# A change to a kernel

A Trainium2 kernel in raw Bass. Each change is traced through the code before it is run; then its result is given, and at the end why.

## The inputs

From the reference program:

~~~python
D_MODEL = 1024
BATCH = 1
SEQ = 256
DEPTH = 1
GRID_W = 64
CTX_LEN = 256
EPS = 1e-6
GLA_HEADS = 4
GLA_DK = 64
GLA_DV = 128
GLA_QK = GLA_HEADS * GLA_DK
GLA_V = GLA_HEADS * GLA_DV
GLA_RANK = 16
GLA_GATE_NORM = 16.0
GLA_CHUNK = 16
SSD_HEADDIM = 64
SSD_INNER = 512
SSD_HEADS = SSD_INNER // SSD_HEADDIM
SSD_GROUPS = 2
SSD_HEADS_PER_GROUP = SSD_HEADS // SSD_GROUPS
SSD_STATE = 128
SSD_CHUNK = 128
SSD_CONV_DIM = SSD_INNER + 2 * SSD_GROUPS * SSD_STATE
SSD_CONV_K = 3
MIX_WIDTH = GLA_V + SSD_INNER
IN_SPLITS = (GLA_QK, GLA_QK, GLA_V, GLA_V, GLA_RANK, SSD_INNER, SSD_CONV_DIM, SSD_HEADS)
IN_DIM = sum(IN_SPLITS)
IN_OFFSETS = tuple(int(o) for o in np.cumsum(IN_SPLITS)[:-1])
N_EXPERTS = 32
TOP_K = 4
D_FF = 1024
SWIGLU_LIMIT = 7.0
SWIGLU_ALPHA = 1.702
MOE_BLOCK = 256
kernel_name = "hybrid_gla_ssd_moe_prefix_dit"
~~~

The reference program's inputs, by name, type and shape:

~~~text
x: float32 [1, 256, 1024]
c: float32 [1, 1024]
ctx: float32 [1, 256, 1024]
c_ctx: float32 [1024]
w_mod: float32 [1, 1024, 6144]
b_mod: float32 [1, 6144]
norm1: float32 [1, 1024]
w_in: float32 [1, 1024, 3096]
gla_w_gk_up: float32 [1, 2, 16, 256]
gla_b_gk: float32 [1, 2, 256]
gla_norm: float32 [1, 128]
ssd_conv_w: float32 [1, 3, 3, 1024]
ssd_conv_b: float32 [1, 1024]
ssd_dt_bias: float32 [1, 2, 8]
ssd_A_log: float32 [1, 2, 8]
ssd_D: float32 [1, 8]
ssd_norm: float32 [1, 512]
w_out: float32 [1, 1024, 1024]
norm2: float32 [1, 1024]
w_router: float32 [1, 1024, 32]
b_router: float32 [1, 32]
w_gate_up: float32 [1, 32, 1024, 2048]
b_gate_up: float32 [1, 32, 2048]
w_down: float32 [1, 32, 1024, 1024]
b_down: float32 [1, 32, 1024]
final_norm: float32 [1024]
~~~

## The kernel

This version passes the check below. Parts that the changes do not touch are left out, as marked.

~~~python
from contextlib import ExitStack
import concourse.bass as bass
from concourse import mybir
F32 = mybir.dt.float32
I32 = mybir.dt.int32
ALU = mybir.AluOpType
ACT = mybir.ActivationFunctionType
AX = mybir.AxisListType
P = 128
D = 1024
KC = D // P
T = 256
TX = 256
NT = T // P
EPS = 1e-6
GH, DK, DV = 4, 64, 128
RANK = 16
GATE_NORM = 16.0
BLK = 64
NB = T // BLK
NPT = P // BLK
KNEAR, KV = NPT * P, NPT * (P + T)
CLAMP = 40.0
SH, HP, SG, NS = 8, 64, 2, 128
HPG = SH // SG
SI = SH * HP
GRID = 64
ROWS = T // GRID
NE = 32
FF = 1024
SLOTS = 64
NJ = NE + 15
FEW = 4
LIMIT, ALPHA = 7.0, 1.702
UNIT = 2048
N_SMALL = 9
NSLOT = 12
FSLOT = 10
N_MOD1, N_IN, N_MOD2, N_OUT = 8, 12, 16, 4
N_FRONT = N_MOD1 + N_IN + N_MOD2 + N_OUT
SPAN = 384
def bc(ap, shape):
    return ap.to_broadcast(shape)
def last_jobs(nc, S, step, total, nblk, incl, last, ones):
    V = nc.vector
    TS, STT = V.tensor_scalar, V.scalar_tensor_tensor
    step(TS(nblk, total, SLOTS + 0.5, 1.0, ALU.is_gt, ALU.add))
    for b in range(2, T // SLOTS):
        step.settle()
        step(STT(out=nblk, in0=total, scalar=b * SLOTS + 0.5, in1=nblk, op0=ALU.is_gt, op1=ALU.add))
    step.settle()
    step(V.tensor_tensor_scan(incl, bc(ones[:, 0:1], [P, NE]), nblk, 0.0, ALU.mult, ALU.add))
    step.settle()
    TS(last, incl, -1.0, None, ALU.add).then_inc(S["last_jobs"], 1)
def job_tables(nc, S, step, nblk, incl, job_no, w, JE, JQ, ints):
    V = nc.vector
    TT, TS = V.tensor_tensor, V.tensor_scalar
# ... lines 58 to 60 left out
    step.settle()
    step(V.tensor_reduce(JE, w, AX.X, ALU.add))
    step.settle()
    step(TT(w, w, row(nblk), ALU.mult))
    step.settle()
    step(V.tensor_reduce(JQ, w, AX.X, ALU.add))
    step.settle()
    step(TT(JQ, job_no[:, 0:n], JQ, ALU.subtract))
    step.settle()
    step(TS(JQ, JQ, float(T // SLOTS - 1), None, ALU.min))
    step.settle()
    step(V.tensor_copy(ints[:, 0:n], JE))
    step.settle()
    V.tensor_copy(ints[:, n:2 * n], JQ).then_inc(S["job_tables"], 1)
def layer_kernel(nc, A, out):
    with ExitStack() as ctx:
        def sb(name, cols, parts=P, dt=F32):
            return ctx.enter_context(nc.sbuf_tensor(name, [parts, cols], dt))[:]
        def sem(name):
            return ctx.enter_context(nc.semaphore(name))
        ring = sb("ring", NSLOT * UNIT)
        bank = [ctx.enter_context(nc.psum_tensor(f"bank{i}", [P, 512], F32))[:] for i in range(8)]
        def slot(i):
            return ring[:, i * UNIT:(i + 1) * UNIT]
        conv = ring[:, FSLOT * UNIT:].rearrange("p (m t) -> p m t", m=8)
        o_sb = ring[:, FSLOT * UNIT:FSLOT * UNIT + 1024]
        y_acc = ring[:, FSLOT * UNIT + 1024:FSLOT * UNIT + 2048]
        hA = sb("hA", 4096)
        hT = hA.rearrange("p (k t) -> p k t", k=KC)
        xs_tm = hA[:, 0:2048].rearrange("p (t c) -> p t c", t=4)
        xdt = hA[:, 2048:4096].rearrange("p (t d c) -> p t d c", t=2, d=2)
        brows = hA[0:NE, 0:3072]
        cB = sb("cB", 4096)
        xbc = cB.rearrange("p (m t) -> p m t", m=8)
        xw = cB[:, 0:2048].rearrange("p (t d c) -> p t d c", t=2, d=2)
        cbm = cB[:, 2048:2048 + 4 * SPAN].rearrange("p (d g c) -> p d g c", d=2, g=2)
        b_tm = cB[:, 3584:4096].rearrange("p (t g s) -> p t g s", t=2, g=2)
        mixT = cB[:, 0:2048].rearrange("p (k t) -> p k t", k=KC)
        h2 = cB[:, 2048:4096].rearrange("p (t c) -> p t c", t=NT)
        dB = sb("dB", 2048)
        k_fm = dB[:, 0:1024].rearrange("p (c t) -> p c t", c=2)
        q_fm = dB[:, 1024:1536].rearrange("p (c t) -> p c t", c=2)
        gk_fm = dB[0:RANK, 1536:2048]
        dt_fm = dB[64:64 + SH, 1536:2048]
        n2row = dB[:, 0:1024]
        fnrow = dB[:, 1024:2048]
        fB = sb("fB", 4096)
        vgz = fB[:, 0:3072].rearrange("p (t c) -> p t c", t=2)
        vx = fB[:, 3072:4096].rearrange("p (t c) -> p t c", t=2)
        h2T = fB[:, 0:2048].rearrange("p (k t) -> p k t", k=KC)
        gB = sb("gB", 4 * 2 * 257 + 2 * 1536)
        pre = gB[:, 0:2056].rearrange("p (n s t) -> p n s t", n=4, s=2)
        kv = [gB[:, 2056 + KV * i:2056 + KV * (i + 1)] for i in range(4)]
        soft = gB[:, 2056:2056 + 2048].rearrange("p (n t) -> p n t", n=4)
        sq = [gB[:, 512 * i:512 * (i + 1)] for i in range(KC)]
        rstd1 = gB[:, 4096:4608]
        sqout = gB[:, 4096:5120]
        g1b, sh2b, w2b, g2b = (gB[:, 1024 * i:1024 * (i + 1)] for i in range(4))
        pB = sb("pB", 2560)
        ld = pB[:, 0:2048].rearrange("p (n t) -> p n t", n=4)
        pt = pB[:, 0:4 * SPAN].rearrange("p (d e c) -> p d e c", d=2, e=2)
        seg = [pB[:, SPAN * i:SPAN * (i + 1)] for i in range(4)]
        x_tm = pB[:, 0:2048].rearrange("p (t c) -> p t c", t=2)
        qv = [sb(f"qv{i}", 256) for i in range(2)]
        kx = [sb(f"kx{i}", 256) for i in range(2)]
        qd_ = sb("qd", 512)
        qd = [qd_[:, 0:T], qd_[:, T:2 * T], dB[:, 1536:1536 + T], dB[:, 1536 + T:2048]]
        kxT = sb("kxT", 256)
        gS = sb("gS", 256).rearrange("p (d v) -> p d v", d=2)
        sS = sb("sS", 1024).rearrange("p (d c) -> p d c", d=2)
        mask = [sb(f"mask{d}", SPAN) for d in range(2)]
        upper, ones, lower = mask[0][:, 0:P], mask[0][:, P:2 * P], mask[1][:, 0:P]
        s_upper, s_lower, ident = sb("s_upper", P), sb("s_lower", P), sb("ident", P)
        slot_no = sb("slot_no", 2 * SLOTS)
        part_no = sb("part_no", SLOTS)
        cs = sb("cs", KC * 32).rearrange("p (k c) -> p k c", k=KC)
        c_in = sb("c_in", KC * 2).rearrange("p (k c) -> p k c", k=KC)
        modrow = sb("modrow", 1024).rearrange("p (r c) -> p r c", r=2)
        modrow1 = pB[:, 2048:2560]
        modc = sb("modc", 32).rearrange("p (g c) -> p g c", g=16)
        bmodT, n1T = sb("bmodT", 16), sb("n1T", KC)
        bgk = sb("bgk", 4)
        wup = dB[0:RANK, 1024:1536].rearrange("r (d c) -> r d c", d=2)
        wgk = pB[:, 0:KC * RANK].rearrange("p (k c) -> p k c", k=KC)
        wdt = cB[:, 4096 - KC * SH:].rearrange("p (k c) -> p k c", k=KC)
        convw = sb("convw", 72).rearrange("p (m j) -> p m j", m=8)
        convb = sb("convb", 8)
        gnrow, snrow = sb("gnrow", DV), pB[:, 2048:2560]
        d_row, dtb, negA = sb("d_row", SH), sb("dtb", 16), sb("negA", 16)
        dtb3, negA3 = (v.rearrange("p (d h) -> p d h", d=2) for v in (dtb, negA))
# ... lines 151 to 156 left out
        stat = sb("stat", 32)
        wr = gS.rearrange("p d v -> p (d v)").rearrange("p (k e) -> p k e", k=KC)
        brrow = sb("brrow", NE)
        lg = fB[:, 3776:3840].rearrange("p (t e) -> p t e", t=2)
        top8 = fB[:, 3840:3856].rearrange("p (t e) -> p t e", t=2)
        rt = [kxT[:, 64 * i:64 * i + 64].rearrange("p (t e) -> p t e", t=2) for i in range(4)]
        RT, GT = (qv[1][:, P * i:P * i + 2 * (NE + 1)].rearrange("p (t j) -> p t j", t=2) for i in range(2))
        JE, JQ = kx[0][:, 0:NJ + 1], kx[0][:, P:P + NJ + 1]
        ints = sb("ints", 2 * (NJ + 1) + NE, dt=I32)
        int_e = lambda j: ints[0:1, bass.ds(j, 1)]
        int_q = lambda j: ints[0:1, bass.ds(j + NJ + 1, 1)]
        int_last = lambda e: ints[0:1, bass.ds(e + 2 * (NJ + 1), 1)]
        cnt = fB[:, 3856:3952].rearrange("p (i e) -> p i e", i=3)
        S_j = fB[:, 2048:2176].rearrange("p (t s) -> p t s", t=2)
        SG_j = fB[:, 2176:2432].rearrange("p (t s) -> p t s", t=2)
        SGT = fB[:, 2432:2688].rearrange("p (t c) -> p t c", t=2)
        xg = fB[:, 2688:3200].rearrange("p (k s) -> p k s", k=KC)
        gm = fB[:, 3200:3712]
        sig = sS.rearrange("p d c -> p (d c)")[:, 0:512]
        act = sS.rearrange("p d c -> p (d c)")[:, 512:1024]
        actT = modrow.rearrange("p r c -> p (r c)")[:, 0:512].rearrange("p (q c) -> p q c", q=4)
        ysb = modrow.rearrange("p r c -> p (r c)")[:, 512:1024]
        job_sel = fB[0:NE, 3712:3776]
        jobs_w = fB[:, 0:(NJ + 1) * NE].rearrange("p (i e) -> p i e", e=NE)
        slot_q = cB[:, 0:2 * T]
        job_no = cB[:, 2 * T:2 * T + NJ + 1]
        loaded = [sem(f"slot{i}_loaded") for i in range(NSLOT)]
        names = """ones_ready zeroed consts cT_in xT_in norm_in small_in sn_in mr late_in
        cs_ready sq_ready sq_summed rinv_ready rstd_ready xh_ready mod1_used row1_ready modc_ready hl_ready hx_ready
        fm_done fm_evac gate_done gate_read soft_arg soft_ready conv_ready conv_act
        dtT_ready tm_done tm_evac dt_ready dt_exp dt_sp negA_ready misc_filled misc_read
        kvarg_ready exp_ready kvmul_ready score_done pt_ready o_done o_copied
        mod2_scaled mod2_used modsum_ready
        eac_ready xw_ready rb_done arg_ready segexp_ready segm_ready ydiag_done
        silu_ready gla_sq gst gsq yz_ready ssd_sq sst ssq mix_ready
        op_done op_read xnew_ready nsq nst h2_ready log_done ex_ready ex_done sel_made rank_done
        last_jobs job_tables slots_ready s_ready gather_done xg_ready sel_ready sel_used gm_ready up_read sig_ready
        act_ready actT_done actT_ready sg_ready sgt_done sgt_ready y_ready scat_done moe_used moe_done
        fsq fst out_ready stored dve act pool""".split()
        S = {n: sem(n) for n in names}
        class Steps:
            def __init__(self, eng, sm):
                self.eng, self.sm, self.n = eng, sm, 0
            def __call__(self, ins):
                self.n += 1
                ins.then_inc(self.sm, 1)
            def settle(self):
                self.eng.wait_ge(self.sm, self.n)
        MISC = (bank[2], bank[7])
        M_MODT, M_CB, M_B = 0, 1, 3
        M_ACOL = 4
        M_ROWS = (11, 12, 13, 14, 29, 30, 31, 32)
        M_GLA = (5, 7, 9, 15)
        M_X = 17
        X_ORDER = (2, 3, 0, 1)
        M_ST = 21
        M_YOFF = 23
        M_MIXT = (27, 28, 33, 34)
        M_H2T = 35
        def in_item_bank(i):
            return bank[3 + i % 2]
        def op_bank(r):
            return bank[(3, 4, 1, 0)[r]]
        def rb_bank(i):
            return bank[(3, 4, 1, 0)[i % 4]]
        FM = [("gk", 0, True)] + [("xbc", m, m < 6) for m in range(8)] + [("k", 0, True), ("k", 1, True),
                                                                       ("q", 0, False), ("q", 1, False)]
        TM = [("dt", 0, 0), ("v", 0, 0), ("v", 0, 1), ("v", 1, 0), ("v", 1, 1),
              ("g", 0, 0), ("g", 1, 0), ("z", 0, 0), ("z", 1, 0)]
        U_IN = N_MOD1
        U_MOD2 = U_IN + N_IN
        U_OUT = U_MOD2 + N_MOD2
        def consumed(u):
            if u < U_IN:
                return S["mod1_used"], u + 1
            if u < U_IN + 6:
                return S["fm_done"], 2 * (u - U_IN) + 3
            if u < U_MOD2:
                return S["tm_done"], (3, 5, 6, 7, 8, 9)[u - U_IN - 6]
            if u < U_OUT:
                r, k = divmod(u - U_MOD2, KC)
                return (S["mod2_used"], (KC - 1) * r + k) if k else (S["misc_filled"], M_ROWS[4 * r + 3] + 1)
            return S["op_done"], 4 if u < U_OUT + 2 else 8
        def front_slot(u):
            return slot(u % FSLOT)
        def await_unit(eng, u):
            eng.wait_ge(loaded[u % FSLOT], 16 * (u // FSLOT + 1))
        GU = A["w_gate_up"].rearrange("e (k p) f -> e k p f", p=P)
        DN = A["w_down"].rearrange("e (i k p) f -> e i p k f", p=P, k=2)
        block = ctx.enter_context(nc.Block())
        @block.sync
        def _(sp):
            sp.dma_start(c_in, A["c2"].rearrange("k p c -> p k c")).then_inc(S["cT_in"], 16)
            def front_unit(u):
                if u >= FSLOT:
# ... lines 252 to 260 left out
                else:
                    i = u - U_OUT
                    src = A["w_out"][2 * i * P:2 * (i + 1) * P, :].rearrange("(k p) n -> p k n", p=P)
                    dst = dst.rearrange("p (k n) -> p k n", k=2)
                sp.dma_start(dst, src).then_inc(loaded[u % FSLOT], 16)
            sp.dma_start(hT[:, :, 0:T], A["xT"].rearrange("k p t -> p k t")).then_inc(S["xT_in"], 16)
            sp.dma_start(hT[:, :, T:T + TX], A["ctxT"].rearrange("k p t -> p k t")).then_inc(S["xT_in"], 16)
            for u in range(N_FRONT):
                front_unit(u)
            def expert_unit(i, gate_up, down):
                dst = slot(i)
                if i < KC:
                    sp.dma_start(dst, gate_up[i]).then_inc(loaded[i], 16)
                else:
                    sp.dma_start(dst.rearrange("p (k n) -> p k n", k=2), down[i - KC]).then_inc(loaded[i], 16)
            for i in range(NSLOT):
                if i < FSLOT:
                    sp.wait_ge(*consumed(N_FRONT - FSLOT + i))
                else:
                    sp.wait_ge(S["mix_ready"], 2)
                expert_unit(i, GU[0], DN[0])
            def dyn(e):
                return (GU[bass.ds(e, 1)].rearrange("e k p f -> (e k) p f"),
                        DN[bass.ds(e, 1)].rearrange("e i p k f -> (e i) p k f"))
# ... lines 285 to 294 left out
            sp.wait_ge(S["stored"], 16 * NT)
        @block.gpsimd
        def _(pool):
            step = Steps(pool, S["pool"])
            small = [(bgk, A["bgk"]), (wup, A["wup"]),
                     (convw, A["convw"]), (convb, A["convb"]),
# ... lines 301 to 304 left out
            assert len(small) == N_SMALL
            nc.gpsimd.memset(cs, 0.0).then_inc(S["zeroed"], 1)
            nc.gpsimd.memset(mask[0], 1.0).then_inc(S["ones_ready"], 1)
            pool.dma_start(bmodT, A["bmodT"]).then_inc(S["norm_in"], 16)
            pool.dma_start(n1T, A["n1T"]).then_inc(S["norm_in"], 16)
            pool.dma_start(wgk, A["wgk"].rearrange("k p c -> p k c")).then_inc(S["norm_in"], 16)
            pool.dma_start(wdt, A["wdt"].rearrange("k p c -> p k c")).then_inc(S["norm_in"], 16)
            pool.wait_ge(S["ones_ready"], 1)
            step(nc.gpsimd.memset(mask[1], 1.0))
            step(nc.gpsimd.memset(ident, 0.0))
            step(nc.gpsimd.iota(
                slot_no.rearrange("p (a s) -> p a s", a=2), [[0, 2], [1, SLOTS]], base=0, channel_multiplier=0,
                allow_small_or_imprecise_dtypes=True))
            step(nc.gpsimd.iota(part_no, [[0, SLOTS]], base=0, channel_multiplier=1,
                                allow_small_or_imprecise_dtypes=True))
            step.settle()
            for d, sgn in ((0, 1), (1, -1)):
                for b in (0, 2):
                    v = mask[d][:, b * P:(b + 1) * P]
                    step(nc.gpsimd.affine_select(out=v, in_=v, compare_op=ALU.is_ge, fill=0.0, base=0,
                                                 pattern=[[sgn, P]], channel_multiplier=-sgn))
            step(nc.gpsimd.affine_select(out=ident, in_=ident, compare_op=ALU.not_equal, fill=1.0, base=0,
                                         pattern=[[-1, P]], channel_multiplier=1))
            step(nc.gpsimd.affine_select(out=s_upper, in_=ones, compare_op=ALU.is_gt, fill=0.0, base=0,
                                         pattern=[[1, P]], channel_multiplier=-1))
            step(nc.gpsimd.affine_select(out=s_lower, in_=ones, compare_op=ALU.is_gt, fill=0.0, base=0,
                                         pattern=[[-1, P]], channel_multiplier=1))
            step.settle()
            nc.gpsimd.memset(stat, 0.0).then_inc(S["consts"], 1)
            for dst, src in small:
                pool.dma_start(dst, src).then_inc(S["small_in"], 16)
            for g in range(4):
                pool.dma_start(modrow[32 * g:32 * g + 1], A["b_mod2"][:, g:g + 1, :].rearrange("r g c -> g r c")
                               ).then_inc(S["mr"], 16)
            pool.wait_ge(S["misc_filled"], M_MODT + 1)
            pool.dma_start(snrow, A["ssd_norm"].partition_broadcast(P)).then_inc(S["sn_in"], 16)
            for r in range(2):
                acc = front_slot(U_MOD2 + KC * r)
                for k in range(KC):
                    u = U_MOD2 + KC * r + k
                    pool.wait_ge(S["mod2_scaled"], KC * r + k + 1)
                    if k == 0:
                        continue
                    if k > 1:
                        pool.wait_ge(S["mod2_used"], (KC - 1) * r + k - 1)
                    nc.gpsimd.tensor_tensor(acc, acc, front_slot(u), ALU.add).then_inc(S["mod2_used"], 1)
                pool.wait_ge(S["mod2_used"], (KC - 1) * (r + 1))
                pool.wait_ge(S["mr"], 64)
                for g in range(4):
                    row = acc[32 * g:32 * g + 1, 512 * g:512 * (g + 1)]
                    nc.gpsimd.tensor_tensor(row, row, modrow[32 * g:32 * g + 1, r, :], ALU.add
                                            ).then_inc(S["modsum_ready"], 1)
                    pool.wait_ge(S["modsum_ready"], 4 * r + g + 1)
            pool.wait_ge(S["kvmul_ready"], 4)
            pool.wait_ge(S["o_done"], 2)
            pool.dma_start(wr, A["w_router"].rearrange("(k p) e -> p k e", p=P)).then_inc(S["late_in"], 16)
            pool.dma_start(n2row, A["norm2"].partition_broadcast(P)).then_inc(S["late_in"], 16)
            pool.dma_start(fnrow, A["final_norm"].partition_broadcast(P)).then_inc(S["late_in"], 16)
            pool.wait_ge(S["ydiag_done"], SH)
            pool.wait_ge(S["segm_ready"], 2 * SH)
            pool.dma_start(x_tm, A["x"].rearrange("(t p) c -> p t c", p=P)).then_inc(S["late_in"], 16)
            pool.dma_start(brows, A["b_moe"]).then_inc(S["late_in"], 16)
            pool.wait_ge(S["op_done"], 8)
            nc.gpsimd.iota(job_no, [[1, NJ + 1]], base=0, channel_multiplier=0,
                           allow_small_or_imprecise_dtypes=True).then_inc(S["slots_ready"], 1)
            nc.gpsimd.iota(slot_q.rearrange("p (q a s) -> p q a s", a=2, s=SLOTS),
                           [[SLOTS, T // SLOTS], [0, 2], [1, SLOTS]], base=0, channel_multiplier=0,
                           allow_small_or_imprecise_dtypes=True).then_inc(S["slots_ready"], 1)
        @block.scalar
        def _(sc):
            step = Steps(sc, S["act"])
            A_ = nc.scalar.activation
            sc.wait_ge(S["cT_in"], 16)
            sc.wait_ge(S["zeroed"], 1)
            A_(cs[:, :, 0:2], c_in, ACT.Silu).then_inc(S["cs_ready"], 1)
            sc.wait_ge(S["xT_in"], 32)
            for k in range(KC):
                A_(sq[k], hT[:, k, :], ACT.Square).then_inc(S["sq_ready"], 1)
# ... lines 383 to 388 left out
            def fm_evac(i):
                kind, m, with_ctx = FM[i]
                n = T + TX if with_ctx else T
                src = in_item_bank(i)
                sc.wait_ge(S["fm_done"], i + 1)
                if kind == "gk":
                    A_(dt_fm, src[64:64 + SH, 0:n], ACT.Copy).then_inc(S["dtT_ready"], 1)
                    A_(gk_fm, src[0:RANK, 0:n], ACT.Copy).then_inc(S["fm_evac"], 1)
                elif kind == "xbc":
                    A_(xbc[:, m, 0:n], src[:, 0:n], ACT.Copy).then_inc(S["fm_evac"], 1)
                elif kind == "k":
                    A_(k_fm[:, m, :], src, ACT.Copy).then_inc(S["fm_evac"], 1)
                else:
                    A_(q_fm[:, m, :], src[:, 0:n], ACT.Copy, scale=DK ** -0.5).then_inc(S["fm_evac"], 1)
            def conv_silu(m):
                n = T + TX if m < 6 else T
                sc.wait_ge(S["conv_ready"], m + 1)
                A_(conv[:, m, 0:n], conv[:, m, 0:n], ACT.Silu).then_inc(S["conv_act"], 1)
            def mod2_scale(m):
                await_unit(sc, U_MOD2 + m)
                w = front_slot(U_MOD2 + m)
                A_(w, w, ACT.Copy, scale=cs[:, m % KC, 0:1]).then_inc(S["mod2_scaled"], 1)
# ... lines 411 to 422 left out
            def tm_evac(i):
                kind, half, c = TM[i]
                b = in_item_bank(len(FM) + i)
                sc.wait_ge(S["tm_done"], i + 1)
                if kind == "dt":
                    A_(dtr, b[:, 0:4 * SH].rearrange("p (t h) -> p t h", t=4), ACT.Copy).then_inc(S["tm_evac"], 1)
                    return
                col = {"v": 0, "g": 512, "z": 1024}[kind] + 256 * half
                dst = (vx if c else vgz)[:, :, col:col + 256]
                A_(dst, b.rearrange("p (t c) -> p t c", t=2), ACT.Copy).then_inc(S["tm_evac"], 1)
            tm_evac(0)
            sc.wait_ge(S["small_in"], 16 * N_SMALL)
            A_(negA, negA, ACT.Exp).then_inc(S["negA_ready"], 1)
            sc.wait_ge(S["dt_ready"], 1)
# ... lines 437 to 455 left out
            def mod_row(i):
                sc.wait_ge(S["misc_filled"], M_ROWS[i] + 1)
                sc.wait_ge(S["misc_read"], M_ROWS[i])
                A_(gB[:, 512 * i:512 * (i + 1)], MISC[M_ROWS[i] % 2], ACT.Identity,
                   bias=1.0 if i in (4, 5) else 0.0).then_inc(S["misc_read"], 1)
            def o_copy(c):
                sc.wait_ge(S["o_done"], c + 1)
                ov_ = o_sb.rearrange("p (t h v) -> p t h v", t=2, h=GH)
                for e in range(2):
                    src = bank[5 + e].rearrange("p (t c v) -> p t c v", t=2, c=2)[:, :, c, :]
                    A_(ov_[:, :, 2 * c + e, :], src, ACT.Copy).then_inc(S["o_copied"], 1)
            mod2_scale(3)
            tm_evac(1)
# ... lines 469 to 504 left out
            def mix_t(half, t):
                m = M_MIXT[2 * half + t]
                sc.wait_ge(S["misc_filled"], m + 1)
                sc.wait_ge(S["misc_read"], m)
                A_(mixT[:, 4 * half:4 * half + 4, t * P:(t + 1) * P],
                   MISC[m % 2].rearrange("p (q c) -> p q c", q=4), ACT.Copy).then_inc(S["misc_read"], 1)
# ... lines 511 to 529 left out
            def h2_t(t):
                for half in range(2):
                    m = M_H2T + 2 * t + half
                    sc.wait_ge(S["misc_filled"], m + 1)
                    sc.wait_ge(S["misc_read"], m)
                    A_(h2T[:, 4 * half:4 * half + 4, t * P:(t + 1) * P],
                       MISC[m % 2].rearrange("p (q c) -> p q c", q=4), ACT.Copy).then_inc(S["misc_read"], 1)
# ... lines 537 to 549 left out
            def job(j):
                sc.wait_ge(S["gm_ready"], j + 1)
                A_(sig, gm, ACT.Sigmoid, scale=ALPHA).then_inc(S["sig_ready"], 1)
# ... lines 553 to 574 left out
        def _(pe):
            mm = nc.tensor.matmul
            def misc_begin(i):
                if i >= 2:
                    pe.wait_ge(S["misc_read"], i - 1)
                return MISC[i % 2]
            def mod_unit(u, dst, k, used):
                await_unit(pe, u)
                w = front_slot(u)
                for g in range(4):
                    last = mm(dst[32 * g:32 * g + 32, :], cs[:, k, :], w[:, 512 * g:512 * (g + 1)],
                              start=(k == 0), stop=(k == KC - 1))
                last.then_inc(used, 1)
            pe.wait_ge(S["ones_ready"], 1)
            for k in range(KC):
                pe.wait_ge(S["sq_ready"], k + 1)
                mm(bank[1], ones, sq[k], start=(k == 0), stop=(k == KC - 1)).then_inc(S["sq_summed"], 1)
            pe.wait_ge(S["cs_ready"], 1)
            for k in range(KC):
                mod_unit(k, bank[0], k, S["mod1_used"])
            pe.wait_ge(S["consts"], 1)
            b = misc_begin(M_MODT)
            pe.wait_ge(S["row1_ready"], 1)
# ... lines 598 to 600 left out
            def fm_chunk(i):
# ... lines 602 to 608 left out
                else:
                    w = wgk
                    pe.wait_ge(S["norm_in"], 64)
                if i >= 2:
                    pe.wait_ge(S["fm_evac"], i - 1)
# ... lines 614 to 621 left out
            def fm_unit(a):
                fm_chunk(a)
                fm_chunk(a + 1)
            fm_chunk(0)
            fm_unit(1)
            pe.wait_ge(S["small_in"], 16 * N_SMALL)
            pe.wait_ge(S["fm_evac"], 1)
            for n in range(4):
# ... lines 630 to 696 left out
            def mod_row(i):
                b = misc_begin(M_ROWS[i])
                pe.wait_ge(S["modsum_ready"], 4 * (i // 4 + 1))
                g = i % 4
                mm(b, ones, front_slot(U_MOD2 + KC * (i // 4))[:, 512 * g:512 * (g + 1)], start=True, stop=True
                   ).then_inc(S["misc_filled"], 1)
# ... lines 703 to 760 left out
            def x_t(i):
                b = misc_begin(M_X + i)
                t = X_ORDER[i]
                for m in range(4):
                    last = nc.tensor.transpose(b[:, m * P:(m + 1) * P], conv[:, m, t * P:(t + 1) * P], ident)
                last.then_inc(S["misc_filled"], 1)
# ... lines 767 to 817 left out
            def ssd_out(h):
                pe.wait_ge(S["segm_ready"], 2 * h + 2)
                if h == 0:
                    pe.wait_ge(S["o_copied"], 4)
                for t in range(2):
                    dst = bank[5 + t][:, h * HP:(h + 1) * HP]
                    terms = [(0, 0, 0), (1, 0, 0), (1, 1, 1)] if t == 0 else [(0, 0, 1), (0, 1, 2), (1, 1, 2)]
                    for x, (d, jt, s) in enumerate(terms):
                        last = mm(dst, seg[(2 * h + d) % 4][:, s * P:(s + 1) * P], xdt[:, jt, d, h * HP:(h + 1) * HP],
                                  start=(x == 0), stop=(x == 2))
                last.then_inc(S["ydiag_done"], 1)
# ... lines 829 to 831 left out
            def mix_t(half, t):
                b = misc_begin(M_MIXT[2 * half + t])
                pe.wait_ge(S["mix_ready"], half + 1)
                for q in range(4):
                    col = 512 + (4 * half + q) * P
                    last = nc.tensor.transpose(b[:, q * P:(q + 1) * P], vgz[:, t, col:col + P], ident)
                last.then_inc(S["misc_filled"], 1)
# ... lines 839 to 846 left out
            def out_proj(r, half):
                t, c = divmod(r, 2)
                for k in range(4 * half, 4 * half + 4):
                    await_unit(pe, U_OUT + k // 2)
                    w = front_slot(U_OUT + k // 2)[:, (k % 2) * 1024 + c * 512:(k % 2) * 1024 + c * 512 + 512]
                    last = mm(op_bank(r), mixT[:, k, t * P:(t + 1) * P], w, start=(k == 0), stop=(k == KC - 1),
                              skip_group_check=True)
                last.then_inc(S["op_done"], 1)
            for i in range(4, 8):
# ... lines 856 to 860 left out
            mix_t(1, 0)
            mix_t(1, 1)
            pe.wait_ge(S["misc_read"], M_MIXT[3] + 1)
            for r in range(4):
                out_proj(r, 1)
            def keep_warm(n):
                for _ in range(n):
                    mm(bank[3], ones, h2[:, 0, 0:512], start=True, stop=True)
            def gate_up_bias(j):
                pe.wait_ge(S["sel_ready"], j + 1)
                for b, col in ((bank[0], 0), (bank[1], FF)):
                    for half in range(2):
                        mm(b[64 * half:64 * half + 64, :], job_sel, brows[:, col + 512 * half:col + 512 * half + 512],
                           start=True, stop=False)
            for t in range(2):
                for half in range(2):
                    b = misc_begin(M_H2T + 2 * t + half)
                    pe.wait_ge(S["h2_ready"], 2 * t + half + 1)
                    for q in range(4):
                        k = 4 * half + q
                        last = nc.tensor.transpose(b[:, q * P:(q + 1) * P], h2[:, t, k * P:(k + 1) * P], ident)
                    last.then_inc(S["misc_filled"], 1)
                if t == 1:
                    keep_warm(1)
                pe.wait_ge(S["misc_read"], M_H2T + 2 * t + 2)
                for k in range(KC):
                    last = mm(bank[5][:, t * NE:(t + 1) * NE], h2T[:, k, t * P:(t + 1) * P], wr[:, k, :],
                              start=(k == 0), stop=(k == KC - 1))
                last.then_inc(S["log_done"], 1)
                if t == 0:
                    keep_warm(2)
            pe.wait_ge(S["late_in"], 80)
            gate_up_bias(0)
            keep_warm(2)
            b = bank[6]
            pe.wait_ge(S["sel_made"], 1)
            sel = rt[0]
            mm(b[:, 0:NE], s_upper, sel[:, 0, :], start=True, stop=True)
            mm(b[:, NE:2 * NE], s_upper, sel[:, 1, :], start=True, stop=False)
            mm(b[:, NE:2 * NE], ones, sel[:, 0, :], start=False, stop=True)
            mm(b[:, 2 * NE:3 * NE], ones, sel[:, 0, :], start=True, stop=False)
            mm(b[:, 2 * NE:3 * NE], ones, sel[:, 1, :], start=False, stop=True).then_inc(S["rank_done"], 1)
            def acc(t, half):
                return bank[4 + 2 * t + half]
            def gather(j):
                pe.wait_ge(S["s_ready"], j + 1)
                for k in range(KC):
                    for t in range(2):
                        last = mm(bank[3][:, k * SLOTS:(k + 1) * SLOTS], h2[:, t, k * P:(k + 1) * P], S_j[:, t, :],
                                  start=(t == 0), stop=(t == 1))
                last.then_inc(S["gather_done"], 1)
            gather(0)
            def scatter(jobs, first=False, final=False):
                pe.wait_ge(S["y_ready"], jobs + 1)
                pe.wait_ge(S["sgt_ready"], jobs + 1)
                for t in range(2):
                    for half in range(2):
                        rows = slice(64 * half, 64 * half + 64)
                        last = mm(acc(t, half), SGT[rows, t, :], ysb[rows, :], start=first, stop=final,
                                  skip_group_check=True)
                        if final:
                            last.then_inc(S["moe_done"], 1)
                return last
            def job(j, first=False):
# ... lines 925 to 928 left out
                for k in range(KC):
                    pe.wait_ge(loaded[k], 16 * (e + 1 + N_FRONT // FSLOT))
                    w = slot(k)
                    for b, col in ((bank[0], 0), (bank[1], FF)):
                        for half in range(2):
                            last = mm(b[64 * half:64 * half + 64, :], xg[:, k, :],
                                      w[:, col + 512 * half:col + 512 * half + 512], start=False, stop=(k == KC - 1))
                    last.then_inc(S["moe_used"], 1)
                scatter(j, first).then_inc(S["scat_done"], 1)
                pe.wait_ge(S["sg_ready"], j + 1)
                for t in range(2):
                    last = nc.tensor.transpose(bank[2][:, t * P:(t + 1) * P], SG_j[:, t, :], ident)
                last.then_inc(S["sgt_done"], 1)
                pe.wait_ge(S["act_ready"], j + 1)
                for q in range(4):
                    last = nc.tensor.transpose(bank[0][:, q * P:(q + 1) * P], act[:, q * P:(q + 1) * P], ident)
                last.then_inc(S["actT_done"], 1)
                gather(j + 1)
                pe.wait_ge(S["sgt_ready"], j + 2)
                for half in range(2):
                    last = mm(bank[2][64 * half:64 * half + 64, :], job_sel,
                              brows[:, 2 * FF + 512 * half:2 * FF + 512 * half + 512], start=True, stop=False)
                last.then_inc(S["sel_used"], 1)
                pe.wait_ge(S["actT_ready"], j + 1)
                for c in range(KC):
                    s = KC + c // 2
                    if c % 2 == 0:
                        front = N_FRONT // FSLOT if s < FSLOT else 0
                        pe.wait_ge(loaded[s], 16 * (e + 1 + front))
                    hh, q = divmod(c, 4)
                    for half in range(2):
                        last = mm(bank[2][64 * half:64 * half + 64, :], actT[:, q, 64 * hh:64 * hh + 64],
                                  slot(s)[:, (c % 2) * 1024 + 512 * half:(c % 2) * 1024 + 512 * half + 512],
                                  start=False, stop=(c == KC - 1))
                    if c % 2 == 1:
                        last.then_inc(S["moe_used"], 1)
            job(0, first=True)
            pe.wait_ge(S["job_tables"], 1)
            with pe.Fori(1, NE) as j:
# ... lines 968 to 972 left out
            with pe.If(last > NE + FEW - 1):
                with pe.Fori(NE + FEW, NJ) as j:
                    with pe.If(last > j - 1):
                        job(j)
            scatter(last + 1, final=True)
        @block.vector
        def _(v):
            V = nc.vector
            step = Steps(v, S["dve"])
            TT, TS, STT = V.tensor_tensor, V.tensor_scalar, V.scalar_tensor_tensor
            def misc_wait(i):
                v.wait_ge(S["misc_filled"], i + 1)
                return MISC[i % 2]
            def misc_read(ins):
                ins.then_inc(S["misc_read"], 1)
# ... lines 988 to 996 left out
            b = misc_wait(M_MODT).rearrange("p (q g c) -> p g q c", q=4, g=4)
            v.wait_ge(S["norm_in"], 64)
            bm = bmodT.rearrange("p (g q) -> p g q", g=4)
            mc = modc.rearrange("p (g q) c -> p g q c", g=4)
# ... lines 1001 to 1014 left out
            def conv_chunk(m):
                v.wait_ge(S["fm_evac"], m + 2)
                if m == 0:
                    v.wait_ge(S["small_in"], 16 * N_SMALL)
                x, y = xbc[:, m, :], conv[:, m, :]
                n = T + TX if m < 6 else T
# ... lines 1021 to 1045 left out
            step.settle()
            TT(soft, ld, soft, ALU.subtract).then_inc(S["soft_arg"], 1)
            conv_chunk(1)
            v.wait_ge(S["soft_ready"], 1)
# ... lines 1050 to 1069 left out
            step.settle()
            TT(dtt, dtt, dta, ALU.subtract).then_inc(S["dt_ready"], 1)
            def args(n):
                d, b = n % 2, n % 2
# ... lines 1074 to 1095 left out
            def mults(n):
                c, d = divmod(n, 2)
                b = n % 2
                v.wait_ge(S["exp_ready"], 4 * (n + 1))
                kn = k_fm[:, c, 0:P] if d == 0 else k_fm[:, c, P:2 * P]
                near = kv[n][:, 0:KNEAR].rearrange("p (b j) -> p b j", b=NPT)
                far = kv[n][:, KNEAR:KV].rearrange("p (b j) -> p b j", b=NPT)
                step(TT(near, near, bc(kn.rearrange("p (a j) -> p a j", a=1), [P, NPT, P]), ALU.mult))
                step(TT(far, far, bc(k_fm[:, c, 0:T].rearrange("p (a j) -> p a j", a=1), [P, NPT, T]), ALU.mult))
                step(TT(qv[b], qv[b], q_fm[:, c, :], ALU.mult))
                step(TT(qd[n], qd[n], q_fm[:, c, :], ALU.mult))
                TT(kx[b], kx[b], k_fm[:, c, T:T + TX], ALU.mult).then_inc(S["kvmul_ready"], 1)
            def scores(n):
                c, d = divmod(n, 2)
                if n == 0:
                    v.wait_ge(S["kvarg_ready"], 1)
                if n >= 2:
                    v.wait_ge(S["o_done"], 1)
                for e in range(2):
                    v.wait_ge(S["score_done"], 2 * n + e + 1)
                    TT(pt[:, d, e, :], bank[e][:, 0:SPAN], mask[d], ALU.mult).then_inc(S["pt_ready"], 1)
                v.wait_ge(S["misc_read"], M_GLA[n])
                misc_read(V.tensor_copy(kxT, misc_wait(M_GLA[n])[:, 0:256]))
                misc_read(V.tensor_copy(gS[:, d, :], misc_wait(M_GLA[n] + 1)[:, 0:DV]))
# ... lines 1120 to 1127 left out
            step.settle()
            TS(a_tm, a_tm, -1.0, None, ALU.mult).then_inc(S["dt_exp"], 1)
            args(1)
            for g in range(SG):
# ... lines 1132 to 1207 left out
            def seg_mult(i):
                h, d = divmod(i, 2)
                v.wait_ge(S["segexp_ready"], i + 1)
                TT(seg[i % 4], seg[i % 4], cbm[:, d, h // HPG, :], ALU.mult).then_inc(S["segm_ready"], 1)
            v.wait_ge(S["o_done"], 2)
            seg_arg(0)
            for i in range(2 * SH):
# ... lines 1215 to 1223 left out
                if i == 6:
                    step.settle()
                    gv = vgz[:, :, 512:1024]
                    TT(gv, gv, o_sb.rearrange("p (t c) -> p t c", t=2), ALU.mult).then_inc(S["mix_ready"], 1)
            v.wait_ge(S["segm_ready"], 2 * SH)
            v.wait_ge(S["ydiag_done"], SH)
# ... lines 1230 to 1234 left out
            v.wait_ge(S["ssd_sq"], 1)
            step(TS(stat[:, 8:12], stat[:, 8:12], SG / SI, EPS, ALU.mult, ALU.add))
            step.settle()
            V.reciprocal(stat[:, 8:12], stat[:, 8:12]).then_inc(S["sst"], 1)
            v.wait_ge(S["ssq"], 1)
            v.wait_ge(S["sn_in"], 16)
            for t in range(2):
                for g in range(SG):
                    c = slice(256 * g, 256 * (g + 1))
                    last = STT(out=vgz[:, t, 1024 + 256 * g:1024 + 256 * (g + 1)], in0=ya[:, t, c],
                               scalar=stat[:, 8 + 2 * t + g:9 + 2 * t + g], in1=snrow[:, c], op0=ALU.mult, op1=ALU.mult)
            last.then_inc(S["mix_ready"], 1)
            v.wait_ge(S["late_in"], 80)
            v.wait_ge(S["misc_read"], M_ROWS[5] + 1)
            step(TT(w2b, w2b, n2row, ALU.mult))
            step(V.memset(RT, -1.0))
            step(V.memset(GT, 0.0))
            for t in range(2):
                for half in range(2):
                    r = 2 * t + half
                    v.wait_ge(S["op_done"], 5 + r)
                    cols = slice(512 * half, 512 * half + 512)
                    tm_ = fB[:, 3072 + 512 * half:3584 + 512 * half] if t else fB[:, cols]
                    TT(tm_, op_bank(r), g1b[:, cols], ALU.mult).then_inc(S["op_read"], 1)
                    v.wait_ge(S["op_read"], r + 1)
# ... lines 1260 to 1266 left out
                step.settle()
                V.reciprocal(st, st).then_inc(S["nst"], 1)
                v.wait_ge(S["nsq"], 3 * t + 3)
                halves = [slice(512 * half, 512 * half + 512) for half in range(2)]
                for c in halves:
                    step(STT(out=h2[:, t, c], in0=x_tm[:, t, c], scalar=st, in1=w2b[:, c], op0=ALU.mult, op1=ALU.mult))
                step.settle()
                for c in halves:
                    TT(h2[:, t, c], h2[:, t, c], sh2b[:, c], ALU.add).then_inc(S["h2_ready"], 1)
                if t == 0:
                    v.wait_ge(S["misc_read"], M_ROWS[7] + 1)
                    V.memset(ysb, 0.0).then_inc(S["y_ready"], 1)
            TS(job_sel, part_no[0:NE, :], 0.0, None, ALU.is_equal).then_inc(S["sel_ready"], 1)
            v.wait_ge(S["log_done"], 2)
            b = bank[5][:, 0:2 * NE].rearrange("p (t e) -> p t e", t=2)
            step(TT(lg, b, bc(brrow.rearrange("p (a e) -> p a e", a=1), [P, 2, NE]), ALU.add))
            step.settle()
            for t in range(2):
                step(V.max(top8[:, t, :], lg[:, t, :]))
            step.settle()
            sel, eq, ce, ex = rt
            for t in range(2):
                m4 = top8[:, t, 3:4]
                step(TS(sel[:, t, :], lg[:, t, :], m4, None, ALU.is_gt))
                step(TS(eq[:, t, :], lg[:, t, :], m4, None, ALU.is_equal))
            step.settle()
            for t in range(2):
                last = TS(ex[:, t, :], lg[:, t, :], top8[:, t, 0:1], None, ALU.subtract)
                if t == 0:
                    step(last)
# ... lines 1297 to 1315 left out
            for t in range(2):
                step(TS(GT[:, t, 0:NE], ex[:, t, :], stat[:, 28 + t:29 + t], None, ALU.mult))
            v.wait_ge(S["rank_done"], 1)
            b = bank[6][:, 0:3 * NE].rearrange("p (i e) -> p i e", i=3)
            step(STT(out=eq, in0=b[:, 0:2, :], scalar=1.0, in1=sel, op0=ALU.add, op1=ALU.mult))
            step.settle()
            step(TS(RT[:, :, 0:NE], eq, -1.0, None, ALU.add))
            step.settle()
            def select_tokens(slots, own):
                for t in range(2):
                    last = TS(S_j[:, t, :], slots, own[:, t, :], None, ALU.is_equal)
                last.then_inc(S["s_ready"], 1)
            def select_gates(slots2, own, gate):
                for t in range(2):
                    last = TS(SG_j[:, t, :], slots2, own[:, t, :], gate[:, t, :], ALU.is_equal, ALU.mult)
                last.then_inc(S["sg_ready"], 1)
            def select_expert(j):
                TS(job_sel, part_no[0:NE, :], JE[0:NE, bass.ds(j, 1)], None, ALU.is_equal).then_inc(S["sel_ready"], 1)
            def xg_copy(j):
                v.wait_ge(S["gather_done"], j + 1)
                V.tensor_copy(xg.rearrange("p k s -> p (k s)"), bank[3]).then_inc(S["xg_ready"], 1)
            def job(j):
                v.wait_ge(S["gather_done"], j + 1)
                e = v.value_load(int_e(j + 1), min_val=0, max_val=NE)
                q = v.value_load(int_q(j + 1), min_val=0, max_val=T // SLOTS - 1)
                select_tokens(slot_q[:, bass.ds(q * (2 * SLOTS), SLOTS)], RT[:, :, bass.ds(e, 1)])
                v.wait_ge(S["moe_used"], NSLOT * j + KC)
                TS(gm, bank[0], LIMIT, None, ALU.min).then_inc(S["gm_ready"], 1)
                TS(act, bank[1], LIMIT, -LIMIT, ALU.min, ALU.max).then_inc(S["up_read"], 1)
                v.wait_ge(S["up_read"], 2 * j + 1)
# ... lines 1346 to 1355 left out
                xg_copy(j + 1)
                select_gates(slot_q[:, bass.ds(q * (2 * SLOTS), 2 * SLOTS)], RT[:, :, bass.ds(e, 1)],
                             GT[:, :, bass.ds(e, 1)])
                v.wait_ge(S["sel_used"], j + 1)
                select_expert(j + 1)
                v.wait_ge(S["moe_used"], NSLOT * (j + 1))
                V.tensor_copy(ysb, bank[2]).then_inc(S["y_ready"], 1)
            select_tokens(slot_no[:, 0:SLOTS], RT[:, :, 0:1])
            step(V.tensor_copy(cnt[:, 2, :], b[:, 2, :]))
            select_gates(slot_no, RT[:, :, 0:1], GT[:, :, 0:1])
# ... lines 1366 to 1403 left out
def kernel(**inputs):
# ... lines 1405 to 1443 left out
    arrays, A = {}, {}
    for name, a in arr.items():
        a = np.ascontiguousarray(a)
        arrays[f"in_{name}"] = a
        A[name] = nc.dram_tensor(f"in_{name}", a.shape, mybir.dt.from_np(a.dtype), kind="ExternalInput").ap()
    out = nc.dram_tensor("out_0", (1, T, D), F32, kind="ExternalOutput").ap()
# ... lines 1450 to 1452 left out
~~~

## The check

Each version is built for the chip and then run in the instruction-level simulator with its race detector on. The run must end, and the outputs must be finite and agree with the reference within bounds. A version can fail by a data race, a semaphore race, a deadlock, NaN or inf, wrong values, a read of memory that it has not written, or a refusal by the build. The simulator fills memory that was never written with NaN and refuses most reads of bytes that still belong to an earlier tile. The race detector takes semaphore waits and drains, with what follows from them, as order. Queue order serves between TensorE's matmuls and transposes, except in the row-tile case below; on another engine it does not order a compute instruction's write after an earlier compute instruction's read, whatever the distance. It also counts as data races, when nothing orders them, two engines on one PSUM bank and 32-partition quadrant, reads included; two matmuls from different row tiles of one tiling mode into one bank and quadrant; and two Pool instructions in which different Q7 cores both read or both write the same 16 partitions, the cores being counted from each operand's start partition. A wait on an engine's compute instruction covers its earlier compute instructions. Most reads of SBUF or PSUM bytes last written under another tensor's name are refused, padding included.

## Change 1, to the kernel above

~~~diff
--- before.py
+++ after.py
@@ -3,6 +3,7 @@
 from concourse import mybir
 F32 = mybir.dt.float32
 I32 = mybir.dt.int32
+BF16 = mybir.dt.bfloat16
 ALU = mybir.AluOpType
 ACT = mybir.ActivationFunctionType
 AX = mybir.AxisListType
@@ -32,6 +33,7 @@
 NJ = NE + 15
 FEW = 4
 LIMIT, ALPHA = 7.0, 1.702
+PARTS = 3
 UNIT = 2048
 N_SMALL = 9
 NSLOT = 12
@@ -89,7 +91,8 @@
         hT = hA.rearrange("p (k t) -> p k t", k=KC)
         xs_tm = hA[:, 0:2048].rearrange("p (t c) -> p t c", t=4)
         xdt = hA[:, 2048:4096].rearrange("p (t d c) -> p t d c", t=2, d=2)
-        brows = hA[0:NE, 0:3072]
+        brows = hA[0:PARTS * NE, 0:2 * FF + D]
+        gu_bias = hA[0:PARTS * NE, 3072:4096].bitcast(BF16)
         cB = sb("cB", 4096)
         xbc = cB.rearrange("p (m t) -> p m t", m=8)
         xw = cB[:, 0:2048].rearrange("p (t d c) -> p t d c", t=2, d=2)
@@ -121,6 +124,7 @@
         pt = pB[:, 0:4 * SPAN].rearrange("p (d e c) -> p d e c", d=2, e=2)
         seg = [pB[:, SPAN * i:SPAN * (i + 1)] for i in range(4)]
         x_tm = pB[:, 0:2048].rearrange("p (t c) -> p t c", t=2)
+        down_bias = pB[0:PARTS * NE, 2048:2560].bitcast(BF16)
         qv = [sb(f"qv{i}", 256) for i in range(2)]
         kx = [sb(f"kx{i}", 256) for i in range(2)]
         qd_ = sb("qd", 512)
@@ -176,12 +180,12 @@
         act = sS.rearrange("p d c -> p (d c)")[:, 512:1024]
         actT = modrow.rearrange("p r c -> p (r c)")[:, 0:512].rearrange("p (q c) -> p q c", q=4)
         ysb = modrow.rearrange("p r c -> p (r c)")[:, 512:1024]
-        job_sel = fB[0:NE, 3712:3776]
+        job_sel = fB[0:PARTS * NE, 3712:3744].bitcast(BF16)
         jobs_w = fB[:, 0:(NJ + 1) * NE].rearrange("p (i e) -> p i e", e=NE)
         slot_q = cB[:, 0:2 * T]
         job_no = cB[:, 2 * T:2 * T + NJ + 1]
         loaded = [sem(f"slot{i}_loaded") for i in range(NSLOT)]
-        names = """ones_ready zeroed consts cT_in xT_in norm_in small_in sn_in mr late_in
+        names = """ones_ready zeroed consts cT_in xT_in norm_in small_in sn_in mr late_in bias_in bias_split
         cs_ready sq_ready sq_summed rinv_ready rstd_ready xh_ready mod1_used row1_ready modc_ready hl_ready hx_ready
         fm_done fm_evac gate_done gate_read soft_arg soft_ready conv_ready conv_act
         dtT_ready tm_done tm_evac dt_ready dt_exp dt_sp negA_ready misc_filled misc_read
@@ -315,8 +319,10 @@
             step(nc.gpsimd.iota(
                 slot_no.rearrange("p (a s) -> p a s", a=2), [[0, 2], [1, SLOTS]], base=0, channel_multiplier=0,
                 allow_small_or_imprecise_dtypes=True))
-            step(nc.gpsimd.iota(part_no, [[0, SLOTS]], base=0, channel_multiplier=1,
-                                allow_small_or_imprecise_dtypes=True))
+            for g in range(PARTS):
+                step.settle()
+                step(nc.gpsimd.iota(part_no[NE * g:NE * (g + 1)], [[0, SLOTS]], base=0, channel_multiplier=1,
+                                    allow_small_or_imprecise_dtypes=True))
             step.settle()
             for d, sgn in ((0, 1), (1, -1)):
                 for b in (0, 2):
@@ -363,7 +369,20 @@
             pool.wait_ge(S["ydiag_done"], SH)
             pool.wait_ge(S["segm_ready"], 2 * SH)
             pool.dma_start(x_tm, A["x"].rearrange("(t p) c -> p t c", p=P)).then_inc(S["late_in"], 16)
-            pool.dma_start(brows, A["b_moe"]).then_inc(S["late_in"], 16)
+            for g in range(PARTS):
+                pool.dma_start(brows[NE * g:NE * (g + 1)], A["b_moe"]).then_inc(S["bias_in"], 16)
+            pool.wait_ge(S["bias_in"], 16 * PARTS)
+            for src, dst in ((brows[:, 0:2 * FF], gu_bias), (brows[:, 2 * FF:2 * FF + D], down_bias)):
+                if dst is down_bias:
+                    pool.wait_ge(S["mix_ready"], 2)
+                for g in range(PARTS):
+                    rows = slice(0, NE * (PARTS - g))
+                    if g:
+                        step(nc.gpsimd.tensor_tensor(src[rows], src[rows], dst[rows], ALU.subtract))
+                        step.settle()
+                    step(nc.gpsimd.tensor_copy(dst[rows], src[rows]))
+                    step.settle()
+            nc.gpsimd.memset(stat[:, 31:32], 0.0).then_inc(S["bias_split"], 1)
             pool.wait_ge(S["op_done"], 8)
             nc.gpsimd.iota(job_no, [[1, NJ + 1]], base=0, channel_multiplier=0,
                            allow_small_or_imprecise_dtypes=True).then_inc(S["slots_ready"], 1)
@@ -870,7 +889,7 @@
                 pe.wait_ge(S["sel_ready"], j + 1)
                 for b, col in ((bank[0], 0), (bank[1], FF)):
                     for half in range(2):
-                        mm(b[64 * half:64 * half + 64, :], job_sel, brows[:, col + 512 * half:col + 512 * half + 512],
+                        mm(b[64 * half:64 * half + 64, :], job_sel, gu_bias[:, col + 512 * half:col + 512 * half + 512],
                            start=True, stop=False)
             for t in range(2):
                 for half in range(2):
@@ -889,7 +908,7 @@
                 last.then_inc(S["log_done"], 1)
                 if t == 0:
                     keep_warm(2)
-            pe.wait_ge(S["late_in"], 80)
+            pe.wait_ge(S["bias_split"], 1)
             gate_up_bias(0)
             keep_warm(2)
             b = bank[6]
@@ -947,7 +966,7 @@
                 pe.wait_ge(S["sgt_ready"], j + 2)
                 for half in range(2):
                     last = mm(bank[2][64 * half:64 * half + 64, :], job_sel,
-                              brows[:, 2 * FF + 512 * half:2 * FF + 512 * half + 512], start=True, stop=False)
+                              down_bias[:, 512 * half:512 * half + 512], start=True, stop=False)
                 last.then_inc(S["sel_used"], 1)
                 pe.wait_ge(S["actT_ready"], j + 1)
                 for c in range(KC):
@@ -1244,7 +1263,7 @@
                     last = STT(out=vgz[:, t, 1024 + 256 * g:1024 + 256 * (g + 1)], in0=ya[:, t, c],
                                scalar=stat[:, 8 + 2 * t + g:9 + 2 * t + g], in1=snrow[:, c], op0=ALU.mult, op1=ALU.mult)
             last.then_inc(S["mix_ready"], 1)
-            v.wait_ge(S["late_in"], 80)
+            v.wait_ge(S["late_in"], 64)
             v.wait_ge(S["misc_read"], M_ROWS[5] + 1)
             step(TT(w2b, w2b, n2row, ALU.mult))
             step(V.memset(RT, -1.0))
@@ -1276,7 +1295,7 @@
                 if t == 0:
                     v.wait_ge(S["misc_read"], M_ROWS[7] + 1)
                     V.memset(ysb, 0.0).then_inc(S["y_ready"], 1)
-            TS(job_sel, part_no[0:NE, :], 0.0, None, ALU.is_equal).then_inc(S["sel_ready"], 1)
+            TS(job_sel, part_no[0:PARTS * NE, :], 0.0, None, ALU.is_equal).then_inc(S["sel_ready"], 1)
             v.wait_ge(S["log_done"], 2)
             b = bank[5][:, 0:2 * NE].rearrange("p (t e) -> p t e", t=2)
             step(TT(lg, b, bc(brrow.rearrange("p (a e) -> p a e", a=1), [P, 2, NE]), ALU.add))
@@ -1330,7 +1349,7 @@
                     last = TS(SG_j[:, t, :], slots2, own[:, t, :], gate[:, t, :], ALU.is_equal, ALU.mult)
                 last.then_inc(S["sg_ready"], 1)
             def select_expert(j):
-                TS(job_sel, part_no[0:NE, :], JE[0:NE, bass.ds(j, 1)], None, ALU.is_equal).then_inc(S["sel_ready"], 1)
+                TS(job_sel, part_no[0:PARTS * NE, :], JE[0:PARTS * NE, bass.ds(j, 1)], None, ALU.is_equal).then_inc(S["sel_ready"], 1)
             def xg_copy(j):
                 v.wait_ge(S["gather_done"], j + 1)
                 V.tensor_copy(xg.rearrange("p k s -> p (k s)"), bank[3]).then_inc(S["xg_ready"], 1)
~~~

### Trace

1. Hunks in order.
 - Adds BF16 and PARTS = 3.
 - `brows` grows to hA[0:96, 0:3072]; new `gu_bias` is hA[0:96, 3072:4096] as BF16; new `down_bias` is pB[0:96, 2048:2560] as BF16.
 - `job_sel` becomes fB[0:96, 3712:3744] as BF16.
 - Semaphores `bias_in` and `bias_split` are added.
 - Pool: three iotas fill `part_no`; three DMAs fill `brows`; a subtract and copy loop runs; a memset of stat[:, 31:32] signals.
 - PE: bias matmuls read `gu_bias` and `down_bias`; the wait on late_in 80 becomes bias_split 1.
 - Vector: late_in 80 becomes 64; both `job_sel` writes cover 96 partitions.

2. Shapes. 1024 fp32 columns of hA become 2048 bf16, which is 2 * FF; the highest slice is FF + 512 + 512 = 2048. 512 columns of pB become 1024 bf16, which is D. 32 columns of fB become 64 bf16, equal to SLOTS and to `part_no`'s width. Every view starts on a 4-byte boundary and stays inside its tensor, so no allocation grows.

3. `part_no`. For g = 0, 1, 2 the iota writes rows 0:32, 32:64, 64:96 with base 0 and channel_multiplier 1, so row p holds p mod 32. Does Pool conflict with itself, given that cores count from the start partition? A `step.settle()` stands before each iota, the first covering the memsets and `slot_no`, and another follows the loop. All pairs are ordered. Rows 96:128 are no longer written; the printed readers stop at `part_no[0:PARTS * NE, :]`.

4. The bias DMAs. Rows 0:32, 32:64, 64:96 each receive A["b_moe"], and `pool.wait_ge(S["bias_in"], 16 * PARTS)` wants 48, the sum of all three. Only the full sum is awaited, so partial increments cannot mislead.

5. Are the wider hA bytes still in use at that time? They alias `hT`, `xs_tm` and `xdt`. Columns 3072:4096 are `xdt` with t = 1, read by `ssd_out` through `xdt[:, jt, d, ...]`. Before the DMA Pool waits `ydiag_done` for SH and `segm_ready` for 2 * SH = 16. The first covers all PE reads through the last head; the second covers the vector instructions up to the last seg_mult. Lines 1230 to 1234 of the vector block are left out; the columns printed as used from there up to the `mix_ready` increment are vgz, stat, ya and snrow. The earlier DMA already replaced rows 0:32 of `xs_tm` and of `xdt` t = 0 under these same waits.

6. `down_bias` overlays `snrow`, which vector reads in four STTs; the last one increments `mix_ready` to 2. Pool reaches `pool.wait_ge(S["mix_ready"], 2)` before the first down_bias copy, because `dst is down_bias` is true for the second tuple. The first increment comes from the i == 6 product, so 2 needs the STT, and a wait on it covers the other three. `x_tm` and `seg` end below column 2048.

7. The split by hand.
 - g = 0: rows 0:96 of dst become bf16(b).
 - g = 1: rows 0:64 have src reduced by dst, then are rounded again.
 - g = 2: rows 0:32 repeat it.
 - Rows 64:96 therefore keep the high part, 32:64 the middle and 0:32 the low part, together about 24 bits of mantissa.

 Each instruction is followed by a settle: the copy after the subtract sees the finished src, and the next subtract sees the finished dst. All start at partition 0, so the same cores own the same rows. Pool touches only SBUF here.

8. The selector. The first `job_sel` gives 1 in rows 0, 32 and 64. Later, `JE[0:PARTS * NE, bass.ds(j, 1)]` needs the expert number in rows 0:96. JE is a 128-row view of kx[0], and `V.tensor_reduce(JE, w, AX.X, ALU.add)` writes it without a partition slice. Part of `job_tables` is left out, but the counts in bank 6 come from matmuls with `ones`, the same on every partition. For expert 5, rows 5, 37 and 69 are 1 and the product is low + middle + high of expert 5's bias. 0 and 1 are exact in bf16, and the scalar is fp32.

9. The matmuls. Stationary is [96, 64] bf16, moving [96, 512] bf16, output 64 partitions of one bank in fp32, 512 columns. Both operands share a dtype and start at partition 0. start=True opens the group and the fp32 matmuls with K = 128 add onto it. Could K = 96 make a row-tile conflict? Its rows begin at 0 and span past 64, so it sits in no smaller row tile beside another; TensorE matmuls complete in program order by the Trainium skill's page on TensorE.

10. Reuse of `job_sel`. Vector waits `S["sel_used"], j + 1` before select_expert(j + 1). That increment is on the last down-bias matmul, after the gate/up bias reads of the same job. PE waits `sel_ready` j + 1 before reading. At first writing, rows 32:96 of columns 3712:3744 held `vx` and `tm_`; those accesses span all 128 partitions, so their ordering with the old rows 0:32 is the ordering for these rows too, though lines 1260 to 1266 are left out.

11. late_in. Printed increments are now wr, n2row, fnrow and x_tm: 4 x 16 = 64. Vector waits 64. Does PE still have wr before the router matmul? It waits `h2_ready`, incremented after vector's wait on 64, which orders wr. The removed wait guarded `brows`; bias_split replaces it. A wait of 80 in a left-out line could never be met; none is printed.

12. bias_split. The memset follows a settle that covers every split instruction, and PE waits for 1 before gate_up_bias(0). Both tables are thereby ordered. The cycle question: Pool needs mix_ready 2, which needs sn_in, sst and ssq, all upstream of bias_split; out_proj and the router matmuls run before PE's new wait. Pool then waits op_done 8, also upstream. No ring forms.

13. Column 31 of `stat`. Does another engine use it during that memset? Printed columns are 8:12 and 28:30; the rest of the uses are left out. An unordered use there would race, but no printed line shows one. Pool's own first memset of stat is covered by the later settles.

14. Weighing. No printed line yields a fault. The riskiest new access is `down_bias` over `snrow`, closed by `pool.wait_ge(S["mix_ready"], 2)`. What remains open is the unseen use of stat column 31 and an unseen wait on late_in. The forecast is a pass.

Verdict before the run: it passes the check (chance of passing: 80 in 100).

### Result

The version passed the check.

## Why change 1 passed

A near version failed with a data race:

~~~text
RaceCondition: Serialization hazard (Pool instruction with Q7 core 2 writing SBUF partitions 32-47 then Pool instruction with Q7 core 0 writing SBUF partitions 32-47): the earlier instruction is Pool instruction #14 and engine Pool is only synchronized with Pool instructions through #6 when the current instruction issues; two Q7 cores both reading, or both writing, the same 16 SBUF partitions at the same time can corrupt data and hang the Pool engine (seen on trn2 hardware). Make the Pool engine wait for the earlier instruction's completion before it issues the current one.
Earlier instruction:
[cut]
~~~

From that version to this one:

~~~diff
--- before.py
+++ after.py
@@ -321,4 +321,5 @@
                 allow_small_or_imprecise_dtypes=True))
             for g in range(PARTS):
+                step.settle()
                 step(nc.gpsimd.iota(part_no[NE * g:NE * (g + 1)], [[0, SLOTS]], base=0, channel_multiplier=1,
                                     allow_small_or_imprecise_dtypes=True))
~~~

The fragile place is the row-group iota loop over `part_no[NE * g:NE * (g + 1)]`. Its views start at partitions 0, 32 and 64, while the Pool instructions just before it (two memsets and the `slot_no` iota) start at 0 and cover 128 partitions. The Q7 cores are counted from an operand's start, so core 2 of those writes 32-47 and core 0 of the g = 1 iota writes 32-47. The buffers differ, but the hazard is per partition.

The near version's message names this: "Q7 core 2 writing SBUF partitions 32-47 then ... core 0 writing SBUF partitions 32-47". The g = 0 iota covers only 32 partitions, cores 0 and 1, so the earlier instruction is one of the 128-partition ones; the message's cut leaves which one open. The later one is the g = 1 iota, the only Pool compute instruction printed before the next settle whose operand starts at partition 32.

The added `step.settle()` inside the loop makes Pool wait for everything counted so far. The settle at g = 0 already covers the memsets and `slot_no`; later trips cover the previous iota. The deciding rule, one core per 16 partitions at a time, comes from the message and the stated check; the Trainium skill's page on GPSIMD adds that consecutive Pool instructions are no barrier. The split loop starts every operand at 0 and settles after each step.

On a chip. No chip run of this version is shown, and a pass in the simulator leaves that open.

The trace in hindsight. The forecast was right. Step 3 decided it: it asked whether Pool conflicts with itself when cores count from the start partition, and closed with the settle covering "the memsets and `slot_no`", the group that holds the other half of the near version's pair. The pass settles for the simulator the doubts left in steps 11 and 13: no left-out wait on `late_in` blocks the run, and no unordered use of `stat` column 31 was reported. Steps 5, 8, 10 and 13 rested partly on left-out lines: part of `job_tables`, and lines after `op_read` and in the vector block.

To carry over. When a Pool instruction is split into pieces whose operands start at other partitions, check that Pool waits for its earlier full-height instructions, even on different buffers, because the Q7 cores are counted from each operand's start partition.
